# A change to a kernel

A Trainium2 kernel in raw Bass. Each change is traced through the code before it is run; then its result is given, and at the end why.

## The inputs

From the reference program:

~~~python
D_MODEL = 1024
BATCH = 1
SEQ = 1024
DEPTH = 2
POOL_WINDOWS = (2, 4, 8, 16)
N_POOL_GROUPS = 4
POOL_GROUP = D_MODEL // N_POOL_GROUPS
HEAD_DIM = 64
N_HEADS = D_MODEL // HEAD_DIM
N_KV_HEADS = 4
GROUP_SIZE = N_HEADS // N_KV_HEADS
N_BRANCH = 3
CMP_LEN = 32
CMP_STRIDE = 16
CMP_HIDDEN = 4 * HEAD_DIM
SLC_LEN = 64
N_SEL = 4
WINDOW = 256
Q_BLOCK = 128
FORCED_SCORE = 1.0e4
N_BUCKETS = 32
MAX_DISTANCE = 128
D_FF = (7 * D_MODEL) // 2
N_EXPERTS = 8
TOP_K = 2
EPS = 1e-6
NEG = -1e30
TINY = 1e-30
kernel_name = "yoco_pool_nsa_moe_hybrid"
_drawn_inputs = setup_inputs
def setup_inputs(seed: int = 0) -> dict:
    key = jax.random.key(seed)
    ks = iter(jax.random.split(key, 32))
    f32 = jnp.float32
    def nrm(shape, fan_in):
        return jax.random.normal(next(ks), shape, f32) * (fan_in ** -0.5)
    def gain(shape):
        return 1.0 + 0.05 * jax.random.normal(next(ks), shape, f32)
    n_a = DEPTH // 2
    n_b = DEPTH - n_a
    n_dense = (DEPTH + 1) // 2
    n_moe = DEPTH // 2
    HD = N_HEADS * HEAD_DIM
    return {
        "x": jax.random.normal(next(ks), (BATCH, SEQ, D_MODEL), f32),
        "rel_bias": 0.5 * jax.random.normal(next(ks), (N_BUCKETS, N_HEADS), f32),
        "norm_mix": gain((DEPTH, D_MODEL)),
        "norm_ffn": gain((DEPTH, D_MODEL)),
        "pool_w": nrm((n_a, N_POOL_GROUPS, POOL_GROUP, POOL_GROUP), POOL_GROUP),
        "pool_scale": gain((n_a, D_MODEL)),
        "norm_kv": gain((D_MODEL,)),
        "w_kv": nrm((D_MODEL, 2 * N_BRANCH * N_KV_HEADS * HEAD_DIM), D_MODEL),
        "g_k": gain((N_BRANCH, HEAD_DIM)),
        "cmp_pos": 0.1 * jax.random.normal(next(ks), (2, CMP_LEN, HEAD_DIM), f32),
        "cmp_w1": nrm((2, CMP_LEN * HEAD_DIM, CMP_HIDDEN), CMP_LEN * HEAD_DIM),
        "cmp_w2": nrm((2, CMP_HIDDEN, HEAD_DIM), CMP_HIDDEN),
        "w_qg": nrm((n_b, D_MODEL, HD + N_BRANCH * N_HEADS), D_MODEL),
        "g_q": gain((n_b, HEAD_DIM)),
        "w_o": nrm((n_b, HD, D_MODEL), HD),
        "ffn_wg": nrm((n_dense, D_MODEL, D_FF), D_MODEL),
        "ffn_wu": nrm((n_dense, D_MODEL, D_FF), D_MODEL),
        "ffn_wd": nrm((n_dense, D_FF, D_MODEL), D_FF),
        "router": nrm((n_moe, D_MODEL, N_EXPERTS), D_MODEL),
        "moe_wg": nrm((n_moe, N_EXPERTS, D_MODEL, D_FF), D_MODEL),
        "moe_wu": nrm((n_moe, N_EXPERTS, D_MODEL, D_FF), D_MODEL),
        "moe_wd": nrm((n_moe, N_EXPERTS, D_FF, D_MODEL), D_FF),
    }
def setup_inputs(seed=0):
    import zlib
    import numpy as np
    out = dict(_drawn_inputs(seed))
    spreads = {}
    factors = {'norm_kv': 2.702, 'g_k': 4.384, 'g_q': 4.023}
    for name, (base, spread) in spreads.items():
        noise = np.random.default_rng([zlib.crc32(name.encode()), seed]).standard_normal(out[name].shape)
        drawn = base * np.exp(spread * noise) if base else spread * noise
        out[name] = __import__('jax').numpy.asarray(drawn.astype(out[name].dtype))
    for name, factor in factors.items():
        out[name] = (out[name] * factor).astype(out[name].dtype)
    return out
~~~

## The kernel

This version passes the check below. Parts that the changes do not touch are left out, as marked.

~~~python
import concourse.bass as bass
from concourse import mybir
from contextlib import ExitStack, contextmanager
F32, F32R, I32, U32 = mybir.dt.float32, mybir.dt.float32r, mybir.dt.int32, mybir.dt.uint32
ALU, ACT, AX = mybir.AluOpType, mybir.ActivationFunctionType, mybir.AxisListType
SEQ, TILES, EPS = 1024, 8, 1e-6
N_GRP, GRP = 4, 256
N_EXP = 8
N_HEADS, N_KV, DH = 16, 4, 64
N_BUCKETS = 32
NEG, LOWEST = -1e30, -3.0e38
NEAR, CB = 384, 120
# ... lines 13 to 29 left out
D = 1024
KT = D // P
# ... lines 32 to 38 left out
def swiglu_jobs(nc, name, wgu, wd, jobs, n_jobs, gather, y_rows, ident, widths):
    with ExitStack() as ctx:
        new_semaphore = ctx.enter_context(phase_semaphores(nc))
        def sb(n, shape, dt=F32):
            return ctx.enter_context(nc.sbuf_tensor(f"{name}_{n}", shape, dt))
        def sem(n):
            return new_semaphore(f"{name}_{n}")
# ... lines 46 to 48 left out
        gu_hi = [sb(f"gu_hi{s}", [P, 2, KT, P], F32R) for s in range(2)]
        gu_lo = [sb(f"gu_lo{s}", [P, 2, KT, P], F32R) for s in range(2)]
# ... lines 51 to 57 left out
        ht_hi = sb("ht_hi", [P, KT, CAP * P], F32R)
        ht_lo = sb("ht_lo", [P, KT, CAP * P], F32R)
# ... lines 60 to 73 left out
        def job_count(eng):
            return n_jobs if isinstance(n_jobs, int) else eng.value_load(n_jobs, min_val=2, max_val=12)
# ... lines 76 to 108 left out
        def _(pool):
# ... lines 110 to 114 left out
            with pool.Fori(0, job_count(pool)) as j:
                pool.wait_ge(s_tr, j * KT + KT)
# ... lines 117 to 126 left out
        def _(act):
            def tr_hi(j1):
                for k in range(KT):
                    act.wait_ge(s_tr, j1 * KT + (k + 1))
                    act.copy(ht_hi[:, k, :], ps[k % 4][:, :]).then_inc(s_tr_hi, 1)
            tr_hi(0)
            with act.Fori(0, job_count(act)) as j:
                def job(tiles):
# ... lines 135 to 153 left out
                    def post_and_split(m, q, s, b, more=None):
                        silu(j * MT + m, s)
                        if more is not None:
# ... lines 157 to 177 left out
        def _(dve):
# ... lines 179 to 182 left out
            def tr_lo(j1):
                for k in range(KT):
                    dve.wait_ge(s_tr_hi, j1 * KT + (k + 1))
                    dve.tensor_tensor(ht_lo[:, k, :], ps[k % 4][:, :], ht_hi[:, k, :], ALU.subtract).then_inc(s_tr_lo, 1)
            tr_lo(0)
            with dve.Fori(0, job_count(dve)) as j:
                def job(tiles):
# ... lines 190 to 206 left out
                    def add_y(q):
                        for u in range(2 * tiles):
# ... lines 209 to 211 left out
                            dve.tensor_tensor(yacc[:, t, h * 512:(h + 1) * 512], yacc[:, t, h * 512:(h + 1) * 512],
                                              y_ps[u % 4][:, :], ALU.add).then_inc(s_yadded, unit)
                    def post_and_split(m, s, b, more=None):
                        product(j * MT + m, s)
                        if more is not None:
# ... lines 217 to 242 left out
        def _(pe):
            pe.sem_inc(s_gu, 2)
            pe.sem_inc(s_yready, 48)
            def transpose_rows(j1):
                pe.wait_ge(s_rows, j1 * 16 * CAP + 16 * CAP)
                for k in range(KT):
                    if k >= 4:
                        pe.wait_ge(s_tr_lo, j1 * KT + (k - 3))
# ... lines 251 to 254 left out
            with pe.Fori(0, job_count(pe)) as j:
                def job(tiles):
                    W = tiles * P
                    unit = 12 // tiles
                    def gate_up(n, s):
# ... lines 260 to 262 left out
                        for half, (out, done) in enumerate(((gate_ps[s], s_gate), (up_ps[s], s_gu))):
                            for k in range(KT):
                                pe.matmul(out[:, 0:W], gu_hi[s][:, half, k, :], ht_hi[:, k, 0:W], start=(k == 0), stop=False)
                                pe.matmul(out[:, 0:W], gu_hi[s][:, half, k, :], ht_lo[:, k, 0:W], start=False, stop=False)
                                last = pe.matmul(out[:, 0:W], gu_lo[s][:, half, k, :], ht_hi[:, k, 0:W],
                                                 start=False, stop=(k == KT - 1))
                            last.then_inc(done, 1)
                    def down(q, b):
# ... lines 271 to 273 left out
                        for u in range(2 * tiles):
# ... lines 275 to 277 left out
                            for a in range(GROUP):
                                rows = slice(t * P, (t + 1) * P)
                                cols = slice(h * 512, (h + 1) * 512)
                                pe.matmul(out, hid_hi[b][:, a, rows], wd_hi[b][:, a, cols], start=(a == 0), stop=False)
                                pe.matmul(out, hid_hi[b][:, a, rows], wd_lo[b][:, a, cols], start=False, stop=False)
                                last = pe.matmul(out, hid_lo[b][:, a, rows], wd_hi[b][:, a, cols],
                                                 start=False, stop=(a == GROUP - 1))
                            last.then_inc(s_yready, unit)
                    pe.wait_ge(s_tr_lo, j * KT + KT)
# ... lines 287 to 303 left out
        self.eng, self.sem, self.base, self.n = eng, sem, base, 0
# ... lines 305 to 308 left out
def row_rstd(pool, chain, rstd, sums, width, minus_half):
    chain.step(pool.tensor_scalar(rstd, sums, 1.0 / width, EPS, ALU.mult, ALU.add))
# ... lines 311 to 319 left out
def begun(i, n):
    return not isinstance(i, int) or i >= n
def broadcast_rows(vector, n):
    return vector.to_broadcast([P, n])
def pool_mixer(nc, x, gain_mix, gain_ffn, pool_scale, pool_w, bands, x_mid, h_ffn):
    with ExitStack() as ctx:
        new_semaphore = ctx.enter_context(phase_semaphores(nc))
        def sb(n, shape, dt=F32):
            return ctx.enter_context(nc.sbuf_tensor(f"pool_{n}", shape, dt))
        def sem(n):
            return new_semaphore(f"pool_{n}")
# ... lines 331 to 333 left out
        diff = [sb(f"diff{s}", [P, KT, P]) for s in range(2)]
# ... lines 335 to 342 left out
        d_ps = [ctx.enter_context(nc.psum_tensor(f"pool_d{s}", [P, KT, P], F32)) for s in range(2)]
        y_ps = [ctx.enter_context(nc.psum_tensor(f"pool_y{s}", [P, D], F32)) for s in range(2)]
        s_const, s_mid_out, s_hf_out = sem("const"), [sem(f"mid_out{s}") for s in range(2)], [sem(f"hf_out{s}") for s in range(2)]
        s_x = [sem(f"x{s}") for s in range(2)]
# ... lines 347 to 355 left out
        def _(sp):
# ... lines 357 to 361 left out
            def tile(i, s):
                sp.wait_ge(s_mid, i + 1)
                sp.dma_start(mid_t[bass.ds(i, 1), :, :].rearrange("a p d -> p (a d)"), mid[s][:, :]).then_inc(s_mid_out[s], 16)
                if begun(i, 1):
                    store_h(i - 1, 1 - s)
# ... lines 367 to 375 left out
        def _(pool):
# ... lines 377 to 383 left out
            def tile(i, s):
                more = not isinstance(i, int) or i + 1 < TILES
                if more:
                    rstd(i + 1, 1 - s, s_sq_x, s_rs_x, i * 2 + 1)
                rstd(i, 2 + s, s_sq_mid, s_rs_mid, i * 2 + (2 if more else 1))
            pairs(pool, tile)
        @block.scalar
        def _(act):
            def load(i, s):
                act.dma_start(xt[s][:, :], x_t[bass.ds(i, 1), :, :].rearrange("a p d -> p (a d)")).then_inc(s_x[s], 16)
            load(0, 0)
            load(1, 1)
            def square_x(i, s):
                act.wait_ge(s_x[s], (i - s) * 8 + 16)
                if begun(i, 1):
                    act.wait_ge(s_sq_x, i)
                if begun(i, 2):
# ... lines 401 to 404 left out
            def tile(i, s):
                act.wait_ge(s_d, i + 1)
                if begun(i, 2):
                    act.wait_ge(s_y, i - 1)
                act.copy(diff[s][:, :, :], d_ps[s][:, :, :]).then_inc(s_diff, 1)
                more = not isinstance(i, int) or i + 1 < TILES
                if more:
                    square_x(i + 1, 1 - s)
                act.wait_ge(s_mid, i + 1)
                if not isinstance(i, int) or i + 2 < TILES:
                    load(i + 2, s)
                act.wait_ge(s_sq_x, i + (2 if more else 1))
                if begun(i, 1):
                    act.wait_ge(s_sq_mid, i)
                if begun(i, 2):
                    act.wait_ge(s_rs_mid, i - 1)
                act.activation(squares[:, :], mid[s][:, :], ACT.Square, accum_out=ss[:, 2 + s:3 + s]).then_inc(s_sq_mid, 1)
            pairs(act, tile)
        @block.vector
        def _(dve):
            dve.wait_ge(s_const, 80)
            def normed_x(i, s):
                dve.wait_ge(s_rs_x, i + 1)
                if begun(i, 2):
                    dve.wait_ge(s_d, i)
                dve.scalar_tensor_tensor(out=xh[s][:, :], in0=xt[s][:, :], scalar=rs[:, s:s + 1], in1=g_mix[:, :],
                                         op0=ALU.mult, op1=ALU.mult).then_inc(s_xh, 1)
            def normed_mid(i, s):
                dve.wait_ge(s_rs_mid, i + 1)
                if begun(i, 2):
                    dve.wait_ge(s_hf_out[s], (i - s) * 8)
                dve.scalar_tensor_tensor(out=hf[s][:, :], in0=mid[s][:, :], scalar=rs[:, 2 + s:3 + s], in1=g_ffn[:, :],
                                         op0=ALU.mult, op1=ALU.mult).then_inc(s_hf, 1)
            normed_x(0, 0)
            def tile(i, s):
                if not isinstance(i, int) or i + 1 < TILES:
                    normed_x(i + 1, 1 - s)
                if begun(i, 1):
                    normed_mid(i - 1, 1 - s)
                dve.wait_ge(s_y, i + 1)
                if begun(i, 2):
                    dve.wait_ge(s_hf, i - 1)
                    dve.wait_ge(s_mid_out[s], (i - s) * 8)
                Chain(dve, s_dve, i).step(dve.tensor_tensor(mid[s][:, :], y_ps[s][:, :], g_scale[:, :], ALU.mult))
                dve.tensor_tensor(mid[s][:, :], mid[s][:, :], xt[s][:, :], ALU.add).then_inc(s_mid, 1)
            pairs(dve, tile)
            normed_mid(TILES - 1, 1)
        @block.tensor
        def _(pe):
            pe.wait_ge(s_const, 80)
            def tile(i, s):
                pe.wait_ge(s_xh, i + 1)
                if begun(i, 2):
                    pe.wait_ge(s_diff, i - 1)
                for c in range(KT):
                    g = c // 2
                    last = pe.matmul(d_ps[s][:, c, :], xh[s][:, c * P:(c + 1) * P], band[:, 1 if begun(i, 1) else 0, g, :],
                                     start=True, stop=not begun(i, 1))
                    if begun(i, 1):
                        last = pe.matmul(d_ps[s][:, c, :], xh[1 - s][:, c * P:(c + 1) * P], band[:, 2, g, :],
                                         start=False, stop=True)
                last.then_inc(s_d, 1)
                pe.wait_ge(s_diff, i + 1)
                if begun(i, 2):
                    pe.wait_ge(s_mid, i - 1)
                for g in range(N_GRP):
                    for k in range(2):
                        last = pe.matmul(y_ps[s][:, g * GRP:(g + 1) * GRP], diff[s][:, 2 * g + k, :], w[:, g, k, :],
                                         start=(k == 0), stop=(k == 1))
                last.then_inc(s_y, 1)
            pairs(pe, tile)
def add_norm(nc, name, a, b, gain, x_out, h_out, ident, xt_hi=None, xt_lo=None, router=None, logits=None):
    with ExitStack() as ctx:
        new_semaphore = ctx.enter_context(phase_semaphores(nc))
        def sb(n, shape, dt=F32):
            return ctx.enter_context(nc.sbuf_tensor(f"{name}_{n}", shape, dt))
        def sem(n):
            return new_semaphore(f"{name}_{n}")
        at = [sb(f"a{s}", [P, D]) for s in range(2)]
        bt = [sb(f"b{s}", [P, D]) for s in range(2)]
        xt = [sb(f"x{s}", [P, D]) for s in range(2)]
        ht = [sb(f"h{s}", [P, D]) for s in range(2)]
        squares = sb("squares", [P, D])
        ss, rs = sb("ss", [P, 2]), sb("rs", [P, 2])
        minus_half = sb("minus_half", [P, 1])
        t_ps = [ctx.enter_context(nc.psum_tensor(f"{name}_t{s}", [P, KT, P], F32)) for s in range(2)]
        if gain is not None:
            g = sb("g", [P, D])
        if router is not None:
            r = sb("r", [P, KT, N_EXP])
            hT = [sb(f"hT{s}", [P, KT, P]) for s in range(2)]
            l_ps = [ctx.enter_context(nc.psum_tensor(f"{name}_l{s}", [P, N_EXP], F32)) for s in range(2)]
# ... lines 497 to 502 stand in the diff
        n_const = (gain is not None) + (router is not None)
        def rows(dram, i):
            return dram[bass.ds(i * P, P), :]
        @block.sync
        def _(sp):
            if gain is not None:
# ... lines 509 to 523 stand in the diff
            pool.wait_ge(s_half, 1)
            def tile(i, s):
                pool.wait_ge(s_sq, i + 1)
                pool.sem_inc(s_seen, 1)
                chain = Chain(pool, s_pool, i)
                row_rstd(pool, chain, rs[:, s:s + 1], ss[:, s:s + 1], D, minus_half[:, :]).then_inc(s_rs, 1)
            pairs(pool, tile)
        @block.scalar
        def _(act):
            def load(i, s):
                act.dma_start(at[s][:, :], rows(a, i)).then_inc(s_in[s], 16)
# ... lines 535 to 548 stand in the diff
                else:
                    if begun(i, 2):
                        act.wait_ge(s_l, i - 1)
                    act.copy(hT[s][:, :, :], t_ps[s][:, :, :]).then_inc(s_hi, 1)
            pairs(act, tile)
        @block.vector
# ... lines 555 to 574 stand in the diff
                                      ALU.subtract).then_inc(s_lo, 1)
                else:
# ... lines 577 to 582 stand in the diff
                pe.wait_ge(s_const, 16 * n_const)
            def tile(i, s):
                pe.wait_ge(s_h, i + 1)
                if begun(i, 2):
                    pe.wait_ge(s_lo, i - 1)
# ... lines 588 to 599 stand in the diff
        new_semaphore = ctx.enter_context(phase_semaphores(nc))
        def sb(n, shape, dt=F32):
            return ctx.enter_context(nc.sbuf_tensor(f"{name}_{n}", shape, dt))
        def sem(n):
            return new_semaphore(f"{name}_{n}")
        HK = KT // 2
        raw = [sb(f"raw{s}", [P, HK, C]) for s in range(2)]
        w_hi = [sb(f"hi{s}", [P, HK, C], F32R) for s in range(2)]
        w_lo = [sb(f"lo{s}", [P, HK, C], F32R) for s in range(2)]
        gains = sb("gains", [P, n_chunks, KT])
        ot = [sb(f"o{s}", [P, C]) for s in range(4)]
        ps = [ctx.enter_context(nc.psum_tensor(f"{name}_ps{b}", [P, C], F32)) for b in range(TILES)]
        s_raw = [sem(f"raw{s}") for s in range(2)]
        s_out = [sem(f"out{s}") for s in range(4)]
        s_gain, s_scaled, s_hi, s_lo, s_first_half, s_ready, s_copied = (
            sem(n) for n in ("gain", "scaled", "hi", "lo", "first_half", "ready", "copied"))
        block = ctx.enter_context(nc.Block())
        @block.sync
        def _(sp):
            if w_gain is not None:
                sp.dma_start(gains[:, :, :], w_gain).then_inc(s_gain, 16)
            with sp.Fori(0, n_chunks) as c:
                for half in range(2):
                    sp.wait_ge(s_lo, c * 2 + half + 1)
                    sp.dma_start(raw[half][:, :, :], w[bass.ds(c * P, P), half * HK * C:(half + 1) * HK * C]
                                 .rearrange("p (k n) -> p k n", k=HK)).then_inc(s_raw[half], 16)
        @block.gpsimd
        def _(pool):
            with pool.Fori(0, n_chunks) as c:
                for i in range(TILES):
                    pool.wait_ge(s_copied, c * TILES + (i + 1 + TILES))
                    pool.dma_start(out[i * P:(i + 1) * P, bass.ds(c * C, C)], ot[i % 4][:, :]).then_inc(s_out[i % 4], 16)
            for s in range(4):
                pool.wait_ge(s_out[s], 16 * 2 * n_chunks)
        @block.scalar
        def _(act):
            if w_gain is not None:
                act.wait_ge(s_gain, 16)
            with act.Fori(0, n_chunks) as c:
                for half in range(2):
                    act.wait_ge(s_raw[half], c * 16 + 16)
                    if half == 0:
                        act.wait_ge(s_first_half, c + 1)
                    else:
                        act.wait_ge(s_ready, c * TILES + 1)
                    if w_gain is not None:
                        for k in range(HK):
                            kk = half * HK + k
                            act.activation(raw[half][:, k, :], raw[half][:, k, :], ACT.Copy,
                                           scale=gains[:, bass.ds(c, 1), kk:kk + 1].rearrange("p a b -> p (a b)")
                                           ).then_inc(s_scaled, 1)
                        act.wait_ge(s_scaled, c * KT + (half + 1) * HK)
                    act.copy(w_hi[half][:, :, :], raw[half][:, :, :]).then_inc(s_hi, 1)
        @block.vector
        def _(dve):
            dve.sem_inc(s_lo, 2)
            dve.sem_inc(s_copied, TILES)
            def copy_out(c, i):
                dve.wait_ge(s_ready, c * TILES + (i + 2))
                if begun(c, 1) or i >= 4:
                    dve.wait_ge(s_out[i % 4], c * 32 + 16 * (i // 4))
                dve.tensor_copy(ot[i % 4][:, :], ps[i][:, :]).then_inc(s_copied, 1)
            def split(c, half):
                dve.wait_ge(s_hi, c * 2 + half + 1)
                dve.tensor_tensor(w_lo[half][:, :, :], raw[half][:, :, :], w_hi[half][:, :, :], ALU.subtract).then_inc(s_lo, 1)
            split(0, 0)
            split(0, 1)
            def split_and_copy_out(c):
                split(c, 0)
# ... lines 669 to 679 left out
        def _(pe):
            pe.sem_inc(s_first_half, 1)
            pe.sem_inc(s_ready, 1)
            with pe.Fori(0, n_chunks) as c:
                for half in range(2):
                    pe.wait_ge(s_lo, c * 2 + half + 3)
                    for i in range(TILES):
                        if half == 0:
                            pe.wait_ge(s_copied, c * TILES + (i + 1))
                        for k in range(HK):
                            kk = half * HK + k
                            rows = slice(i * P, (i + 1) * P)
                            pe.matmul(ps[i][:, :], xt_hi[:, kk, rows], w_hi[half][:, k, :], start=(kk == 0), stop=False)
                            pe.matmul(ps[i][:, :], xt_hi[:, kk, rows], w_lo[half][:, k, :], start=False, stop=False)
                            last = pe.matmul(ps[i][:, :], xt_lo[:, kk, rows], w_hi[half][:, k, :],
                                             start=False, stop=(kk == KT - 1))
# ... lines 696 to 699 left out
def bias_rows(eng, bias_vec, win, rows, done):
    for q in rows:
        eng.dma_start(win[q:q + 1, :, P:3 * P], bias_vec[:, 127 - q:127 - q + 2 * P].rearrange("(a h) n -> a h n", a=1)
                      ).then_inc(done, 16)
def split_heads(nc, qkv, k_gain, ident, kt, qt_dram, gates, bias_vec, win):
    NH = N_HEADS + 2 * N_KV
    with ExitStack() as ctx:
        new_semaphore = ctx.enter_context(phase_semaphores(nc))
        def sb(n, shape, dt=F32):
            return ctx.enter_context(nc.sbuf_tensor(f"heads_{n}", shape, dt))
        def sem(n):
            return new_semaphore(f"heads_{n}")
# ... lines 712 to 726 left out
        s_sq, s_ss, s_rs, s_norm, s_hi, s_lo, s_tr, s_out = (
# ... lines 728 to 731 left out
        def _(sp):
            sp.dma_start(kg[:, :, :], k_gain.to_broadcast([P, 2 * N_KV * DH]).rearrange("p (h d) -> p h d", d=DH)).then_inc(s_const, 16)
            sp.dma_start(gate_raw[:, :, :], qkv[:, 5 * 512:5 * 512 + 3 * N_HEADS].rearrange("(i p) n -> p i n", p=P)).then_inc(s_gate, 16)
            def tile(i, s):
                if begun(i, 2):
                    sp.wait_ge(s_lo, i - 1)
                for h0, col, n in chunks:
                    sp.dma_start(raw[s][:, h0:h0 + n, :], qkv[bass.ds(i * P, P), col:col + n * DH]
                                 .rearrange("p (h d) -> p h d", d=DH)).then_inc(s_raw[s], 16)
            pairs(sp, tile)
        @block.gpsimd
        def _(pool):
# ... lines 744 to 749 left out
            def store(i):
                for half in range(2):
                    pool.wait_ge(s_out, i * 3 + half + 1)
                    pool.dma_start(qt_dram[bass.ds(i * P, P), half * 8 * P:(half + 1) * 8 * P], qt[half][:, :, :].bitcast(F32)
                                   ).then_inc(s_qt_out[half], 16)
            def tile(i, s):
                if not isinstance(i, int) or i + 1 < TILES:
                    rstd(i + 1, 1 - s)
                if begun(i, 1):
                    store(i - 1)
# ... lines 760 to 765 left out
        def _(act):
            act.wait_ge(s_gate, 16)
            act.activation(gate_raw[:, :, :], gate_raw[:, :, :], ACT.Exp, scale=-1.0).then_inc(s_gate_exp, 1)
            def square(i, s):
                act.wait_ge(s_raw[s], (i - s) * 24 + 48)
                if begun(i, 1):
                    act.wait_ge(s_ss, i)
                act.activation(squares[:, :, :], raw[s][:, :, :], ACT.Square).then_inc(s_sq, 1)
            def store(i, s):
                for half in range(2):
                    act.wait_ge(s_tr, i * 3 + half + 1)
                    if begun(i, 1):
                        act.wait_ge(s_qt_out[half], i * 16)
                    act.copy(qt[half][:, :, :], q_ps[half][:, :, :]).then_inc(s_out, 1)
# ... lines 780 to 783 left out
                last.then_inc(s_out, 1)
            square(0, 0)
            bias_rows(act, bias_vec, win, range(P // 2), s_bias)
            def tile(i, s):
                if not isinstance(i, int) or i + 1 < TILES:
                    square(i + 1, 1 - s)
                act.wait_ge(s_norm, i + 1)
                if begun(i, 2):
                    act.wait_ge(s_tr, i * 3 - 3)
                act.copy(qst[s][:, :, 0, :], raw[s][:, 0:N_HEADS, :]).then_inc(s_hi, 1)
                act.copy(kst[s][:, :, 0, :], raw[s][:, N_HEADS:NH, :]).then_inc(s_hi, 1)
                act.copy(kst[s][:, :, 1, :], raw[s][:, N_HEADS:NH, :]).then_inc(s_hi, 1)
                if begun(i, 1):
                    store(i - 1, 1 - s)
# ... lines 798 to 801 left out
        def _(dve):
            dve.wait_ge(s_gate_exp, 1)
            chain = Chain(dve, s_chain, 0)
            chain.step(dve.tensor_scalar(gate_raw[:, :, :], gate_raw[:, :, :], 1.0, None, ALU.add))
            chain.step(dve.reciprocal(gates[:, :, :], gate_raw[:, :, :]))
            dve.wait_ge(s_const, 16)
            def sums(i, s):
                dve.wait_ge(s_sq, i + 1)
                dve.tensor_reduce(ss[s][:, :], squares[:, :, :], AX.X, ALU.add).then_inc(s_ss, 1)
            sums(0, 0)
            def tile(i, s):
                dve.wait_ge(s_rs, i + 1)
                chain = Chain(dve, s_chain, i * 2 + 2)
                chain.step(dve.tensor_tensor(raw[s][:, :, :], raw[s][:, :, :],
                                             ss[s][:, :].rearrange("p (h a) -> p h a", a=1).to_broadcast([P, NH, DH]), ALU.mult))
                dve.tensor_tensor(raw[s][:, N_HEADS:NH, :], raw[s][:, N_HEADS:NH, :], kg[:, :, :], ALU.mult).then_inc(s_norm, 1)
                if not isinstance(i, int) or i + 1 < TILES:
                    sums(i + 1, 1 - s)
                dve.wait_ge(s_hi, i * 3 + 3)
                dve.tensor_tensor(qst[s][:, :, 1, :], raw[s][:, 0:N_HEADS, :], qst[s][:, :, 0, :], ALU.subtract)
                dve.tensor_tensor(kst[s][:, :, 2, :], raw[s][:, N_HEADS:NH, :], kst[s][:, :, 0, :], ALU.subtract)
                chain.step(dve.tensor_tensor(kst[s][:, :, 3, :], raw[s][:, N_HEADS:NH, :], kst[s][:, :, 0, :], ALU.subtract))
                dve.sem_inc(s_lo, 1)
            pairs(dve, tile)
        @block.tensor
        def _(pe):
            def tile(i, s):
                pe.wait_ge(s_lo, i + 1)
                if begun(i, 1):
                    pe.wait_ge(s_out, i * 3)
                for half in range(2):
                    for h in range(8):
                        last = pe.transpose(q_ps[half][:, h, :], qst[s][:, half * 8 + h, :, :].rearrange("p a d -> p (a d)").bitcast(F32), ident)
                    last.then_inc(s_tr, 1)
                for half in range(2):
                    for h in range(4):
                        for hl in range(2):
                            last = pe.transpose(k_ps[half][:, h * 2 + hl, :],
                                                kst[s][:, half * 4 + h, hl * 2:hl * 2 + 2, :].rearrange("p a d -> p (a d)").bitcast(F32), ident)
                last.then_inc(s_tr, 1)
            pairs(pe, tile)
def compress_keys(nc, qkv, pos, w1, w2, kc_gain, ident, kct, vc, bias_vec, win, win_mask, cmpb):
    NBL = 64
    with ExitStack() as ctx:
        new_semaphore = ctx.enter_context(phase_semaphores(nc))
        def sb(n, shape, dt=F32):
            return ctx.enter_context(nc.sbuf_tensor(f"cmp_{n}", shape, dt))
        def sem(n):
            return new_semaphore(f"cmp_{n}")
# ... lines 851 to 868 left out
        s_tr, s_zt, s_blk, s_h, s_hid, s_o, s_fin = (sem(n) for n in ("tr", "zt", "blk", "h", "hid", "o", "fin"))
# ... lines 870 to 900 left out
        def _(act):
# ... lines 902 to 905 left out
            for z in range(2):
                for n in range(2):
                    act.wait_ge(s_h, z * 2 + n + 1)
# ... lines 909 to 918 left out
        def _(dve):
# ... lines 920 to 922 left out
            for z in range(2):
                for l in range(16):
# ... lines 925 to 927 left out
                    dve.tensor_scalar(blk[l % 2][:, :, :], zt[z][:, :, l:l + 8 * (NBL - 1) + 1:8], posT[:, z, l:l + 1], None,
                                      ALU.add).then_inc(s_blk, 1)
# ... lines 930 to 935 left out
            dve.tensor_reduce(ss[:, :], sq[:, :, :], AX.X, ALU.add).then_inc(s_ss, 1)
# ... lines 937 to 942 left out
        def _(pe):
# ... lines 944 to 951 left out
            for z in range(2):
                for l in range(16):
# ... lines 954 to 956 left out
                    for n in range(2):
                        last = pe.matmul(h_ps[n][:, :, :], w1s[z][:, l, n * P:(n + 1) * P], blk[l % 2][:, :, :],
                                         start=(l == 0), stop=(l == 15))
                        if l == 15:
                            last.then_inc(s_h, 1)
                    if l < 15:
                        last.then_inc(s_h_step, 1)
                    else:
                        pe.wait_ge(s_h, z * 2 + 2)
# ... lines 966 to 1006 left out
def attend(nc, qkv, qt_dram, kt, kct, vc, gates, win, cmpb, sel_const, row_valid, ident, ot_dram, side_store):
    with ExitStack() as ctx:
        new_semaphore = ctx.enter_context(phase_semaphores(nc))
        def sb(n, shape, dt=F32):
            return ctx.enter_context(nc.sbuf_tensor(f"att_{n}", shape, dt))
        def sem(n):
            return new_semaphore(f"att_{n}")
        R = N_HEADS // N_KV
        NBL, NSB = 64, 16
# ... lines 1016 to 1087 left out
        def _(pool):
# ... lines 1089 to 1093 left out
            def near_bias(u, r):
# ... lines 1095 to 1100 left out
                pool.tensor_tensor(near[n % 2][:, :].rearrange("p (b c) -> p b c", c=DH),
                                   win[:, 4 * g + r, P:3 * P].rearrange("p (b c) -> p b c", c=DH),
                                   sel[i % 2][:, g, 2 * i - 2:2 * i + 2].rearrange("p (b a) -> p b a", a=1).to_broadcast([P, 4, DH]),
                                   ALU.add).then_inc(s_near, 1)
# ... lines 1105 to 1122 left out
        def _(act):
            def copy_pt(m):
# ... lines 1125 to 1127 left out
                rows = NBL if m in first_pt else P
                act.copy(pt[m % 4][0:rows, :, :], t_ps[m % 2][0:rows, :, :]).then_inc(s_pt_act, 1)
# ... lines 1130 to 1172 left out
        def _(dve):
# ... lines 1174 to 1177 left out
            def copy_pt(m):
# ... lines 1179 to 1181 left out
                rows = NBL if m in first_pt else P
                dve.tensor_copy(pt[m % 4][0:rows, :, :], t_ps[m % 2][0:rows, :, :]).then_inc(s_pt_dve, 1)
            def finish(k):
                u, b = divmod(k, 8)
                i, g = divmod(u, 4)
                dve.wait_ge(s_exp, k + 1)
                if k >= 8:
                    dve.wait_ge(s_win_scaled if b % 2 else s_slc_scaled, (k - 8) // 2 + 1)
                c = slice(k % 8, k % 8 + 1)
                chain.step(dve.reciprocal(sums[:, c], sums[:, c]))
                at = (4 * g + b // 2) * 3 + 1 + b % 2
                dve.tensor_tensor(scale[:, c], sums[:, c], gates[:, i, at:at + 1], ALU.mult).then_inc(s_scale, 1)
            def cmp_bias(i, g):
# ... lines 1195 to 1199 left out
                dve.tensor_tensor(p_cmp[i % 2][:, hs, :], s_ps[n % 2][:, 0:4 * P].rearrange("p (r c) -> p r c", c=P)[:, :, 0:NBL],
                                  cmpb[:, hs, 56 - 8 * i:56 - 8 * i + NBL], ALU.add).then_inc(s_sread, 1)
# ... lines 1202 to 1206 left out
            def cmp_scale(i):
                pc = p_cmp[i % 2]
                dve.wait_ge(s_cexp, i + 1)
                chain.step(dve.tensor_reduce(c_rs[:, :], pc[:, :, :], AX.X, ALU.add))
# ... lines 1211 to 1218 left out
            def select_blocks(i):
                chain.step(dve.tensor_reduce(group_p[:, :, :], shares[:, :, :].rearrange("p (g r) c -> p g c r", r=R), AX.X, ALU.add))
                fours = group_p[:, :, :].rearrange("p g (j c) -> p g j c", c=4)
                chain.step(dve.tensor_reduce(imp[:, :, :], fours[:, :, :, 0:3], AX.X, ALU.add))
                chain.step(dve.scalar_tensor_tensor(out=imp[:, :, :], in0=fours[:, :, :, 3], scalar=0.5, in1=imp[:, :, :],
                                                    op0=ALU.mult, op1=ALU.add))
                chain.step(dve.scalar_tensor_tensor(out=imp[:, :, 1:NSB], in0=fours[:, :, 0:NSB - 1, 3], scalar=0.5,
                                                    in1=imp[:, :, 1:NSB], op0=ALU.mult, op1=ALU.add))
                def per_group(row):
                    return consts[:, row:row + 1, :].to_broadcast([P, N_KV, NSB])
                chain.step(dve.tensor_tensor(imp[:, :, :], imp[:, :, :], per_group(i), ALU.add))
# ... lines 1230 to 1234 left out
                chain.step(dve.tensor_tensor(pick[:, :, :], pick[:, :, :], per_group(TILES + i), ALU.add))
                dve.tensor_scalar(sel[i % 2][:, :, :], pick[:, :, :], 1.0, -NEG, ALU.subtract, ALU.mult).then_inc(s_sel, 1)
                dve.wait_ge(s_sel, i - 1)
            def add_bias(u, b):
# ... lines 1239 to 1246 left out
                if b % 2 or i < 2:
# ... lines 1248 to 1253 left out
                    dve.tensor_tensor_reduce(out, ps[:, 0:keys], win[:, h, 3 * P - keys:3 * P], 1.0, LOWEST,
                                             ALU.add, ALU.max, mx[:, c, 0:1]).then_inc(s_sread, 1)
                    dve.wait_ge(s_sread, n + 1)
                    dve.tensor_scalar(neg_max[:, c:c + 1], mx[:, c, 0:1], -1.0, None, ALU.mult).then_inc(s_negmax, 1)
                else:
                    far = (i - 1) * P
                    out = p_slc[u % 2][:, r, :]
                    chain.step(dve.tensor_tensor_reduce(
                        out[:, 0:far].rearrange("p (b c) -> p b c", c=DH), ps[:, 0:far].rearrange("p (b c) -> p b c", c=DH),
                        bc(sel[i % 2][:, g, 0:2 * i - 2], DH), 1.0, LOWEST, ALU.add, ALU.max, mx[:, c, 0:1]))
                    m = (u - 8) * R + r
                    dve.wait_ge(s_near, m + 1)
                    dve.tensor_tensor_reduce(out[:, far:far + 2 * P], ps[:, far:far + 2 * P], near[m % 2][:, :], 1.0, LOWEST,
                                             ALU.add, ALU.max, mx[:, c, 1:2]).then_inc(s_sread, 1)
# ... lines 1268 to 1274 left out
            for i in range(TILES):
                for g in range(N_KV):
                    u = 4 * i + g
                    for b in range(8):
                        add_bias(u, b)
                        if b >= 2 or u:
                            finish(8 * u + b - 2)
# ... lines 1282 to 1294 left out
            finish(8 * 4 * TILES - 2)
            finish(8 * 4 * TILES - 1)
# ... lines 1297 to 1301 left out
        def _(pe):
# ... lines 1303 to 1344 left out
            def values(m):
# ... lines 1346 to 1351 left out
                rows = NBL if branch == "cmp" else P
                v = vc[:, g, :] if branch == "cmp" else (vw if branch == "win" else vs)[:, t, g * DH:(g + 1) * DH]
                for parity in range(2):
                    last = pe.matmul(o_ps[u % 2][parity * DH:(parity + 1) * DH, 0:2 * P].rearrange("p (a q) -> p a q", a=2), v,
                                     pt[m % 4][0:rows, parity:R:2, :], start=start, stop=stop)
# ... lines 1357 to 1378 left out
def split_rows(nc, src, xt_hi, xt_lo):
    with ExitStack() as ctx:
# ... lines 1381 to 1383 left out
        s_hi, s_lo = (new_semaphore(f"split_{n}") for n in ("hi", "lo"))
        block = ctx.enter_context(nc.Block())
        @block.sync
        def _(sp):
            for k in range(KT):
# ... lines 1389 to 1392 left out
        def _(act):
            for k in range(KT):
                act.wait_ge(s_in[k % 2], 16 * (k // 2 + 1))
                act.copy(xt_hi[:, k, :], raw[k % 2][:, :]).then_inc(s_hi, 1)
        @block.vector
        def _(dve):
            for k in range(KT):
                dve.wait_ge(s_hi, k + 1)
                dve.tensor_tensor(xt_lo[:, k, :], raw[k % 2][:, :], xt_hi[:, k, :], ALU.subtract).then_inc(s_lo, 1)
def route(nc, logits, consts, before, token_ids, slots, weights, jobs, slot_tokens):
    E2 = 2 * N_EXP
    NR = MAX_JOBS + 1
    with ExitStack() as ctx:
        new_semaphore = ctx.enter_context(phase_semaphores(nc))
        def sb(n, shape, dt=F32):
            return ctx.enter_context(nc.sbuf_tensor(f"route_{n}", shape, dt))
        def sem(n):
            return new_semaphore(f"route_{n}")
# ... lines 1411 to 1425 left out
        order, square = sb("order", [P, E2]), sb("square", [P, E2, E2])
# ... lines 1427 to 1467 left out
        def _(dve):
# ... lines 1469 to 1475 left out
            def reduce(out, a, op=ALU.add):
# ... lines 1477 to 1485 left out
            chain.step(dve.scalar_tensor_tensor(out=rest[:, :, :], in0=first[:, :, :], scalar=LOWEST, in1=logits[:, :, :],
                                                op0=ALU.mult, op1=ALU.add))
            best(second[:, :, :], rest[:, :, :], top[1][:, :])
            dve.tensor_tensor(both[:, :, :], first[:, :, :], second[:, :, :], ALU.add).then_inc(s_both, 1)
            dve.tensor_tensor(low[:, :], top[1][:, :], top[0][:, :], ALU.subtract).then_inc(s_low, 1)
            dve.wait_ge(s_exp, 1)
            chain.step(dve.tensor_scalar(low[:, :], ratio[:, :], 1.0, None, ALU.add))
# ... lines 1493 to 1497 left out
            for i in range(1, TILES):
                do(ahead[:, i, :], ahead[:, i - 1, :], counts[:, i - 1, :], ALU.add)
            do(total[:, :], ahead[:, TILES - 1, :], counts[:, TILES - 1, :], ALU.add)
            do(ahead[:, :, :], r_ps[:, :, :], ahead[:, :, :], ALU.add)
# ... lines 1502 to 1504 left out
            chain.step(dve.scalar_tensor_tensor(out=odd[:, :], in0=tiles[:, :], scalar=CAP + 1.0, in1=odd[:, :],
                                                op0=ALU.is_equal, op1=ALU.add))
            do(tiles[:, :], tiles[:, :], odd[:, :], ALU.add)
# ... lines 1508 to 1510 left out
            chain.step(dve.scalar_tensor_tensor(out=ahead[:, :, :], in0=mid(base[:, :], TILES), scalar=float(P), in1=ahead[:, :, :],
                                                op0=ALU.mult, op1=ALU.add))
# ... lines 1513 to 1518 left out
            do(square[:, :, :], mid(have[:, :, :].rearrange("p e c -> p (e c)"), E2), prior, ALU.mult)
            reduce(order[:, :], square[:, :, :])
# ... lines 1521 to 1523 left out
            do(field[:, 1, :, :], last(base[:, :], 2), const("skip").rearrange("p (e c) -> p e c", c=2), ALU.add)
# ... lines 1525 to 1531 left out
def combine(nc, x, y, slots, weights, out):
    with ExitStack() as ctx:
        new_semaphore = ctx.enter_context(phase_semaphores(nc))
        S = 3
        xt, y1, y2 = ([ctx.enter_context(nc.sbuf_tensor(f"comb_{n}{s}", [P, D], F32)) for s in range(S)] for n in ("x", "y1", "y2"))
        s_x = [new_semaphore(f"comb_x{s}") for s in range(S)]
        s_y = [new_semaphore(f"comb_y{s}") for s in range(S)]
        s_out = [new_semaphore(f"comb_out{s}") for s in range(S)]
# ... lines 1540 to 1542 left out
        def _(sp):
            for i in range(TILES):
                s = i % S
                if i >= S:
                    sp.wait_ge(s_out[s], 16 * (i // S))
                sp.dma_start(xt[s][:, :], x[i * P:(i + 1) * P, :]).then_inc(s_x[s], 16)
# ... lines 1549 to 1559 left out
        def _(dve):
            for i in range(TILES):
                s = i % S
                dve.wait_ge(s_x[s], 16 * (i // S + 1))
                dve.wait_ge(s_y[s], 32 * (i // S + 1))
                for choice, yt in enumerate((y1, y2)):
                    dve.scalar_tensor_tensor(out=xt[s][:, :], in0=yt[s][:, :], scalar=weights[:, choice, i:i + 1], in1=xt[s][:, :],
                                             op0=ALU.mult, op1=ALU.add).then_inc(s_sum, 1)
                    dve.wait_ge(s_sum, 2 * i + choice + 1)
        @block.scalar
        def _(act):
            for i in range(TILES):
                s = i % S
                act.wait_ge(s_sum, 2 * i + 2)
                act.dma_start(out[i * P:(i + 1) * P, :], xt[s][:, :]).then_inc(s_out[s], 16)
            for s in range(S):
                act.wait_ge(s_out[s], 16 * len(range(s, TILES, S)))
def trunk(nc, x, onehot, rel_bias, gain_mix0, gain_ffn0, gain_ffn1, pool_w, pool_scale, chunk_gains, w_kvq, k_gains,
          cmp_pos, cmp_w1, cmp_w2, w_o, ffn_wgu, ffn_wd, router, moe_wgu, moe_wd, bands, identity, win_mask,
# ... lines 1579 to 1585 left out
    ot_dram = dram("ot_rows", [P, KT, SEQ])
# ... lines 1587 to 1589 left out
    with ExitStack() as whole:
        def sb(stack, name, shape, dt=F32):
            return stack.enter_context(nc.sbuf_tensor(name, shape, dt))
# ... lines 1593 to 1630 left out
        with ExitStack() as att:
            with ExitStack() as proj:
                xt_hi, xt_lo = (sb(proj, f"xt_{n}", [P, KT, SEQ], F32R) for n in ("hi", "lo"))
# ... lines 1634 to 1645 left out
        with ExitStack() as proj:
            xt_hi, xt_lo = (sb(proj, f"ot_{n}", [P, KT, SEQ], F32R) for n in ("hi", "lo"))
# ... lines 1648 to 1653 left out
        add_norm(nc, "moen", x1, att_out, gain_ffn1, x2, h_moe, ident, router=router, logits=logits)
# ... lines 1655 to 1672 left out
_INS = ["x", "onehot", "rel_bias", "gain_mix0", "gain_ffn0", "gain_ffn1", "pool_w", "pool_scale", "chunk_gains", "w_kvq",
        "k_gains", "cmp_pos", "cmp_w1", "cmp_w2", "w_o", "ffn_wgu", "ffn_wd", "router", "moe_wgu", "moe_wd", "bands",
# ... lines 1675 to 1688 left out
        last = N_BUCKETS - 1
# ... lines 1690 to 1730 left out
def kernel(x, rel_bias, norm_mix, norm_ffn, pool_w, pool_scale, norm_kv, w_kv, g_k, cmp_pos, cmp_w1, cmp_w2, w_qg, g_q,
           w_o, ffn_wg, ffn_wu, ffn_wd, router, moe_wg, moe_wu, moe_wd):
# ... lines 1733 to 1735 left out
    def chunked(w):
        n = w.shape[1] // 512
        return w.reshape(KT, P, n, 512).transpose(2, 1, 0, 3).reshape(n * P, KT * 512)
    def gate_up(wg, wu):
        w = np.stack([wg, wu], 1).reshape(-1, 2, KT, P, MT, P)
        return w.transpose(0, 4, 3, 1, 2, 5).reshape(-1, 2 * D)
    a = {k: np.asarray(v) for k, v in dict(
        x=x, rel_bias=rel_bias, norm_mix=norm_mix, norm_ffn=norm_ffn, pool_w=pool_w, pool_scale=pool_scale, norm_kv=norm_kv,
        w_kv=w_kv, g_k=g_k, cmp_pos=cmp_pos, cmp_w1=cmp_w1, cmp_w2=cmp_w2, w_qg=w_qg, g_q=g_q, w_o=w_o, ffn_wg=ffn_wg,
        ffn_wu=ffn_wu, ffn_wd=ffn_wd, router=router, moe_wg=moe_wg, moe_wu=moe_wu, moe_wd=moe_wd).items()}
    w_all = np.concatenate([a["w_kv"], a["w_qg"][0], np.zeros((D, 6 * 512 - 1536 - 1072), np.float32)], 1)
    gains = np.stack([a["norm_kv"]] * 3 + [a["norm_mix"][1]] * 3)
    arrays = {
        "x": a["x"].reshape(SEQ, D), "rel_bias": a["rel_bias"], "gain_mix0": a["norm_mix"][0:1], "gain_ffn0": a["norm_ffn"][0:1],
        "gain_ffn1": a["norm_ffn"][1:2], "pool_w": a["pool_w"][0], "pool_scale": a["pool_scale"][0:1],
        "chunk_gains": gains.reshape(6, KT, P).transpose(2, 0, 1), "w_kvq": chunked(w_all),
# ... lines 1752 to 1755 left out
        "router": a["router"][0], "moe_wgu": gate_up(a["moe_wg"][0], a["moe_wu"][0]), "moe_wd": a["moe_wd"].reshape(-1, D),
# ... lines 1757 to 1768 left out
~~~

## The check

Each version is built for the chip and then run in the instruction-level simulator with its race detector on. The run must end, and the outputs must be finite and agree with the reference within bounds. A version can fail by a data race, a semaphore race, a deadlock, NaN or inf, wrong values, a read of memory that it has not written, or a refusal by the build. The simulator fills memory that was never written with NaN and refuses most reads of bytes that still belong to an earlier tile.

## Change 1, to the kernel above

~~~diff
--- before.py
+++ after.py
@@ -497,6 +497,7 @@
         s_const, s_half, s_seen = sem("const"), sem("half"), sem("seen")
         s_in = [sem(f"in{s}") for s in range(2)]
         s_out = [sem(f"out{s}") for s in range(2)]
+        s_h_out = [sem(f"h_out{s}") for s in range(2)]
         s_x, s_sq, s_rs, s_pool, s_h, s_t, s_hi, s_lo, s_l = (
             sem(n) for n in ("sum", "sq", "rs", "pool", "h", "t", "hi", "lo", "l"))
         block = ctx.enter_context(nc.Block())
@@ -509,15 +510,21 @@
                 sp.dma_start(g[:, :], broadcast_rows(gain, D)).then_inc(s_const, 16)
             if router is not None:
                 sp.dma_start(r[:, :, :], router.rearrange("(k p) e -> p k e", p=P)).then_inc(s_const, 16)
-            def tile(i, s):
+            def store_x(i, s):
                 sp.wait_ge(s_x, i + 1)
                 sp.dma_start(rows(x_out, i), xt[s][:, :]).then_inc(s_out[s], 16)
+            store_x(0, 0)
+            def tile(i, s):
+                if not isinstance(i, int) or i + 1 < TILES:
+                    store_x(i + 1, 1 - s)
                 if h_out is not None:
                     sp.wait_ge(s_h, i + 1)
-                    sp.dma_start(rows(h_out, i), ht[s][:, :]).then_inc(s_out[s], 16)
+                    sp.dma_start(rows(h_out, i), ht[s][:, :]).then_inc(s_h_out[s], 16)
             pairs(sp, tile)
             for s in range(2):
-                sp.wait_ge(s_out[s], (2 if h_out is not None else 1) * 16 * TILES // 2)
+                sp.wait_ge(s_out[s], 16 * TILES // 2)
+                if h_out is not None:
+                    sp.wait_ge(s_h_out[s], 16 * TILES // 2)
         @block.gpsimd
         def _(pool):
             pool.memset(minus_half[:, :], -0.5).then_inc(s_half, 1)
@@ -535,14 +542,19 @@
                 act.dma_start(bt[s][:, :], rows(b, i)).then_inc(s_in[s], 16)
             load(0, 0)
             load(1, 1)
-            def tile(i, s):
+            def square(i, s):
                 act.wait_ge(s_x, i + 1)
-                if not isinstance(i, int) or i + 2 < TILES:
-                    load(i + 2, s)
                 if begun(i, 1):
                     act.wait_ge(s_sq, i)
                     act.wait_ge(s_rs, i)
                 act.activation(squares[:, :], xt[s][:, :], ACT.Square, accum_out=ss[:, s:s + 1]).then_inc(s_sq, 1)
+            square(0, 0)
+            def tile(i, s):
+                if not isinstance(i, int) or i + 2 < TILES:
+                    act.wait_ge(s_x, i + 1)
+                    load(i + 2, s)
+                if not isinstance(i, int) or i + 1 < TILES:
+                    square(i + 1, 1 - s)
                 act.wait_ge(s_t, i + 1)
                 if router is None:
                     act.copy(xt_hi[:, :, bass.ds(i * P, P)], t_ps[s][:, :, :]).then_inc(s_hi, 1)
@@ -555,20 +567,29 @@
         def _(dve):
             if n_const:
                 dve.wait_ge(s_const, 16 * n_const)
-            def tile(i, s):
+            def add(i, s):
                 dve.wait_ge(s_in[s], (i - s) * 16 + 32)
                 if begun(i, 2):
-                    dve.wait_ge(s_out[s], (i - s) * (16 if h_out is not None else 8))
+                    dve.wait_ge(s_h, i - 1)
+                    dve.wait_ge(s_out[s], (i - s) * 8)
                 dve.tensor_tensor(xt[s][:, :], at[s][:, :], bt[s][:, :], ALU.add).then_inc(s_x, 1)
-                dve.wait_ge(s_x, i + 1)
+            add(0, 0)
+            def tile(i, s):
+                if not isinstance(i, int) or i + 1 < TILES:
+                    add(i + 1, 1 - s)
                 dve.wait_ge(s_rs, i + 1)
                 if begun(i, 2):
                     dve.wait_ge(s_t, i - 1)
+                    if h_out is not None:
+                        dve.wait_ge(s_h_out[s], (i - s) * 8)
                 if gain is None:
                     dve.tensor_scalar(ht[s][:, :], xt[s][:, :], rs[:, s:s + 1], None, ALU.mult).then_inc(s_h, 1)
                 else:
                     dve.scalar_tensor_tensor(out=ht[s][:, :], in0=xt[s][:, :], scalar=rs[:, s:s + 1], in1=g[:, :],
                                              op0=ALU.mult, op1=ALU.mult).then_inc(s_h, 1)
+                if begun(i, 1):
+                    finish(i - 1, 1 - s)
+            def finish(i, s):
                 if router is None:
                     dve.wait_ge(s_hi, i + 1)
                     dve.tensor_tensor(xt_lo[:, :, bass.ds(i * P, P)], t_ps[s][:, :, :], xt_hi[:, :, bass.ds(i * P, P)],
@@ -577,6 +598,7 @@
                     dve.wait_ge(s_l, i + 1)
                     dve.tensor_copy(logits[:, bass.ds(i, 1), :], l_ps[s][:, :].rearrange("p (a e) -> p a e", a=1)).then_inc(s_lo, 1)
             pairs(dve, tile)
+            finish(TILES - 1, 1)
         @block.tensor
         def _(pe):
             if n_const:
@@ -588,12 +610,16 @@
                 for k in range(KT):
                     last = pe.transpose(t_ps[s][:, k, :], ht[s][:, k * P:(k + 1) * P], ident)
                 last.then_inc(s_t, 1)
-                if router is not None:
-                    pe.wait_ge(s_hi, i + 1)
-                    for k in range(KT):
-                        last = pe.matmul(l_ps[s][:, :], hT[s][:, k, :], r[:, k, :], start=(k == 0), stop=(k == KT - 1))
-                    last.then_inc(s_l, 1)
+                if router is not None and begun(i, 1):
+                    route_logits(i - 1, 1 - s)
+            def route_logits(i, s):
+                pe.wait_ge(s_hi, i + 1)
+                for k in range(KT):
+                    last = pe.matmul(l_ps[s][:, :], hT[s][:, k, :], r[:, k, :], start=(k == 0), stop=(k == KT - 1))
+                last.then_inc(s_l, 1)
             pairs(pe, tile)
+            if router is not None:
+                route_logits(TILES - 1, 1)
 def project(nc, name, xt_hi, xt_lo, w, w_gain, n_chunks, out):
     C = 512
     with ExitStack() as ctx:
~~~

### Trace

1. Hunks in order.
- Semaphores: adds the pair `s_h_out`.
- SP: x stores become `store_x`, run one tile ahead. h stores count on `s_h_out[s]`. The final waits are split.
- ACT: `square(i + 1)` moves in front of the `s_t` wait of tile i. `load(i + 2)` has its own `s_x` wait.
- DVE: `add` runs one tile ahead, and `finish` (reading `t_ps` or `l_ps`) one tile behind. `wait_ge(s_x, i + 1)` goes, while waits on `s_h` and `s_h_out` come.
- PE: `route_logits` (writing `l_ps`, reading `hT`) runs one tile behind, with a tail call for tile 7.

2. Names and loops. `finish` and `route_logits` are defined after `tile` but before `pairs(...)` calls it, so both resolve. The body of `pairs` is left out. Its use elsewhere (`begun`, `isinstance(i, int)`) fits tiles 0, 1, a symbolic middle, then the last ones. The row index `(i - 1)` on a symbolic value occurs in `store_h(i - 1, 1 - s)` too. No tensor grows and no operand changes engine.

3. Does the DVE start without a cycle?
- add0 needs `s_in[0]` 32. In tile 0, add1 needs `s_in[1]` 32, then h0 needs `s_rs` 1.
- ACT runs square0 on `s_x` 1, and Pool gives `s_rs` 1.
- ACT tile 0 issues load2 on `s_x` 1, then square1 on `s_x` 2, `s_sq` 1 and `s_rs` 1. add1 precedes h0, so `s_x` 2 does not depend on what ACT still holds back.
- ACT then waits for `s_t` 1, which PE gives after h0.
- DVE tile 1: add2 waits `s_in[0]` 64 (load2 is issued), `s_h` 1 and `s_out[0]` 16. Then come h1 on `s_rs` 2 and finish(0).
- With a router, finish(0) needs `s_l` 1. PE tile 1 gives it after the transposes of h1, and h1 is issued before finish(0).

No cycle forms at the start.

4. Middle, i = 4, s = 0. DVE: add5 waits `s_in[1]` 96, `s_h` 4 and `s_out[1]` 32. The loads of tiles 1, 3 and 5 make 96, the h instructions of tiles 0 to 3 make 4, and x stores 1 and 3 make 32. h4 waits `s_rs` 5, `s_t` 3 and `s_h_out[0]` 32 (h stores 0 and 2). finish(3) waits `s_l` 4, from PE tile 4, which needs `s_h` 5 and `s_lo` 3. finish(2) ran in DVE tile 3, so `s_lo` 3 is met. SP tile 3 stores x4 before h3. add4 precedes h3 on DVE, so this order is live.

5. Last trip. DVE tile 7 skips add8, does h7 and finish(6), and then finish(7) runs. PE tile 7 waits `s_lo` 6, transposes, runs logits 6, and then logits 7 on `s_hi` 8. ACT tile 7 waits `s_l` 6, given in PE tile 6. SP ends on 64 for each `s_out` and each `s_h_out`, which is four stores of 16. Every count closes.

6. The removed `dve.wait_ge(s_x, i + 1)` guarded a same-engine read after write. The VectorE page of the Trainium skill warns that its pipeline drain does not make this safe. h(i) now has `dve.wait_ge(s_rs, i + 1)`. Pool reaches that only after `s_sq` i+1, and the square follows `act.wait_ge(s_x, i + 1)`. The sum is complete before h reads it.

7. Is `xt[s]` overwritten early by add(i)? Its readers for tile i-2 are the square, h and the x store. `s_h` i-1 covers h(i-2), which itself followed `s_rs` i-1 and hence the square. `s_out[s]` at (i-s)*8 covers the store, 16 at i = 2.
Is `ht[s]`? PE is covered by `s_t` i-1, and SP by `s_h_out[s]`.
`at` and `bt` are reloaded after `s_x` i+1.

8. `ss[:, s]` and `rs[:, s]`. square(2) waits `s_rs` 2, so Pool has read the first column. Pool rewrites `rs[:, 0]` after `s_sq` 3. That follows add2, which waited `s_h` 1, so h0's read is over. `squares` is ordered by `s_sq`.

9. Can one DMA semaphore be met by two stores? x store i+2 needs add(i+2), which comes after the wait on store i. h store i+2 needs h(i+2), which comes after `s_h_out`. Loads on `s_in[s]` for i+2 are issued only after `s_x` i+1, past the DVE wait. One transfer group per semaphore is in flight. The split out of the shared `s_out` is what keeps this true with `add` waiting for the x store alone.

10. PSUM reuse of `t_ps[s]`. Transposes of tile i wait `s_lo` i-1. Without a router that follows both the ACT copy and finish(i-2). With a router, `s_lo` follows `s_l`, which followed `s_hi`, so the ACT copy is done. Each `t_ps` is 4096 bytes, two full banks, so the other slot cannot share one. `hT[s]` is rewritten after `s_l` i-1.

11. `l_ps` is 32 bytes per partition, twice. Whether the raw allocator gives each its own bank is not shown. If both shared one, does a matmul into one slot meet a DVE read of the other? logits i runs in PE tile i+1 after `s_lo` i, hence after finish(i-1). That closes tiles 0 to 6. The tail `route_logits(TILES - 1, 1)` has no such new wait: tile 7 waited only `s_lo` 6, so finish(6) reading `l_ps[0]` and logits 7 writing `l_ps[1]` are unordered. These are different bytes, and the logits 6 group is complete, so a bit clear harms no sum. The PSUM page makes it a collision only in one bank and quadrant. In time, logits 7 waits for the transposes' full ACT copy of 1024 elements per partition, while finish(6) copies 8 elements. It stays a risk resting on an unseen allocation.

12. Weighing. Counts, tails and buffer reuse all close. The riskiest new access is h(i) on `xt[s]` without its own `s_x` wait, closed by `dve.wait_ge(s_rs, i + 1)`. The residual doubt is the tail pair on `l_ps`, which would be a bank conflict if the two small tensors share a bank. The forecast is a pass, with a data race as the main alternative.

Verdict before the run: it passes the check (chance of passing: 80 in 100).

### Result

The version passed the check.

## Why change 1 passed

A near version failed with a data race:

~~~text
RaceCondition: Single-core race (core 0)
WRITE(kvn_x0) without proper synchronization with prior op READ(kvn_x0) which is DVE instruction #486, but this WRITE is only synchronized with DVE instructions through #484.
Prior Instruction I-2809 : DVE TensorScalarPtr wait:S[kvn_rs]>=1 out=[dt.float32@kvn_h0_set:[[1024, 128], [1, 1024]]] in=[dt.float32@kvn_x0_set:[[1024, 128], [1, 1024]], dt.float32@kvn_rs_set:[[2, 128], [1, 1]]] op0=AluOpType.mult reverse0=False op1=AluOpType.bypass reverse1=False apply_transpose=False is_tensor_scalar_addr=False is_scalar_tensor_tensor=False is_tensor_tensor_scan=False negate_second_output=False  update:S[kvn_h]++1
[cut]
~~~

From that version to this one:

~~~diff
--- before.py
+++ after.py
@@ -571,4 +571,5 @@
                 dve.wait_ge(s_in[s], (i - s) * 16 + 32)
                 if begun(i, 2):
+                    dve.wait_ge(s_h, i - 1)
                     dve.wait_ge(s_out[s], (i - s) * 8)
                 dve.tensor_tensor(xt[s][:, :], at[s][:, :], bt[s][:, :], ALU.add).then_inc(s_x, 1)
~~~

The likeliest place to break is `add(i + 1, 1 - s)`, which now runs before `finish(i - 1, 1 - s)`. In DVE tile 1, add(2) rewrites `xt[0]`, which h(0) reads. The DMA waits do not cover that read: the refill of `at[0]` and the x store behind `s_out[0]` both depend only on add(0).

The passing line is `dve.wait_ge(s_h, i - 1)`. At i = 2 it asks for 1, the increment carried by h(0) itself.

The near version differs only by lacking that line. Its message names a write to `kvn_x0` against DVE #486, a `TensorScalarPtr` that waits `S[kvn_rs]>=1` and updates `S[kvn_h]++1`, so it is h(0). Ordering reached only #484, likely add(0). The writer is cut off in the message, and is likely add(2).

In the earlier kernel add(2) followed the old tile 0's `dve.wait_ge(s_hi, i + 1)`. That wait implies the transposes, and these waited on `s_h`. Running the add a tile ahead and `finish` a tile behind put that wait after add(2) and removed that cover.

The deciding rule comes from the message: the checker wants an overwrite on the same engine ordered with the earlier read. The Trainium skill's VectorE page warns about read-after-write with no semaphore. It gives no measurement of this overwrite-after-read, so the near version's effect on a chip is not known from what is shown here.

The trace in hindsight. The forecast was right. Step 7 decided it: "`s_h` i-1 covers h(i-2)", and at i = 2 that value is 1, which only h(0) supplies. Step 12 ranked h(i) without its own `s_x` wait as the riskiest access, while the near version's run shows that the overwrite in add(i) also hung on a single line.

Step 2 rested on the left-out body of `pairs`, and step 11 on an unseen PSUM allocation. The pass shows that the checker reported no conflict for the tail pair on `l_ps`. It settles nothing about a chip.

To carry over. When a producer is moved a tile ahead on its own engine, check that its overwrite is still ordered after each last reader of that slot, same-engine readers included, because a wait that used to stand before it may now come after it.
